# A change to a kernel

A Trainium2 kernel in raw Bass. Each change is traced through the code before it is run; then its result is given, and at the end why.

## The inputs

From the reference program:

~~~python
D_MODEL = 1024
BATCH = 1
SEQ = 512
DEPTH = 1
N_GROUPS = 4
GROUP_WIDTH = D_MODEL // N_GROUPS
HEAD_DIM = 64
GROUP_HEADS = GROUP_WIDTH // HEAD_DIM
CONV_CH = GROUP_WIDTH
CONV_WIDTH = 3
NSA_HEADS = GROUP_HEADS
CMP_LEN = 32
CMP_STRIDE = 16
SLC_LEN = 64
N_SLC = 16
WINDOW = 512
CMP_HIDDEN = GROUP_WIDTH
MLA_HEADS = GROUP_HEADS
Q_LORA = 3 * GROUP_WIDTH // 4
KV_LORA = GROUP_WIDTH // 2
NOPE_DIM = HEAD_DIM
ROPE_DIM = HEAD_DIM // 2
V_DIM = HEAD_DIM
ROPE_THETA = 10000.0
SB_HEADS = GROUP_HEADS
N_BUCKETS = 32
MAX_DISTANCE = 128
D_FF = 4 * D_MODEL
Q_BLOCK = 128
EPS = 1e-6
A_SIZES = [CONV_CH] * 3
NSA_SIZES = [NSA_HEADS * HEAD_DIM] + [HEAD_DIM] * 6 + [3 * NSA_HEADS]
MLA_SIZES = [Q_LORA, KV_LORA, ROPE_DIM]
SB_SIZES = [SB_HEADS * HEAD_DIM] * 3
IN_SIZES = A_SIZES + NSA_SIZES + MLA_SIZES + SB_SIZES
IN_COLS = sum(IN_SIZES)
f32 = jnp.float32
MEM_LEN = 256
HG_HEADS = 4
HG_KEY_DIM = 128
HG_VAL_DIM = 128
HG_KW = HG_HEADS * HG_KEY_DIM
HG_CHUNK = 64
def setup_inputs(seed=0):
    out = dict(first_inputs(seed))
    for name, value in second_inputs(seed + 1).items():
        if name != "x":
            out[name + "_2"] = value
    return out
def setup_inputs(seed=0):
    import zlib
    import numpy as np
    out = dict(_drawn_inputs(seed))
    spreads = {}
    factors = {'conv_b': 6.658,
     'nsa_q_norm': 8.0,
     'nsa_k_norm': 8.0,
     'mla_q_a_norm': 7.111,
     'mla_kv_norm': 5.164,
     'mla_q_norm': 7.855,
     'mla_k_norm': 7.165,
     'out_norm_w': 3.592,
     'norm2_w': 3.543,
     'norm_mix_2': 8.0,
     'lower_bounds_2': 8.0,
     'hg_norm_2': 8.0,
     'attn_sink_2': 8.0,
     'norm_mem_2': 8.0,
     'norm_mem_kv_2': 8.0,
     'norm_ffn_2': 20.468,
     'conv_b_2': 56.433,
     'final_norm_2': 8.039}
    for name, (base, spread) in spreads.items():
        noise = np.random.default_rng([zlib.crc32(name.encode()), seed]).standard_normal(out[name].shape)
        drawn = base * np.exp(spread * noise) if base else spread * noise
        out[name] = __import__('jax').numpy.asarray(drawn.astype(out[name].dtype))
    for name, factor in factors.items():
        out[name] = (out[name] * factor).astype(out[name].dtype)
    return out
~~~

## The kernel

This version passes the check below. Parts that the changes do not touch are left out, as marked.

~~~python
import math
from contextlib import ExitStack
import numpy as np
import concourse.bass as bass
from concourse import mybir
ALU = mybir.AluOpType
ACT = mybir.ActivationFunctionType
AX_X = mybir.AxisListType.X
F32 = mybir.dt.float32
F32R = mybir.dt.float32r
I32 = mybir.dt.int32
U32 = mybir.dt.uint32
P = 128
S = 512
D = 1024
TT = S // P
KT = D // P
# ... lines 18 to 32 left out
def make_consts():
    parts = {}
    eye = np.eye(P, dtype=np.float32)
    parts["ident"] = eye
    parts["ones"] = np.ones((P, P), np.float32)
    parts["blk64"] = np.kron(np.eye(2), np.ones((64, 64))).astype(np.float32)
    row, col = np.arange(P)[:, None], np.arange(P)[None, :]
    parts["suffix"] = (row >= col).astype(np.float32)
    parts["strict"] = (row < col).astype(np.float32)
    parts["neg_strict"] = np.where(row < col, 0, MASKED).astype(np.float32)
    j = np.arange(S)[None, :]
    parts["causal"] = np.where(j <= row + (S - P), 0, MASKED).astype(np.float32)
# ... lines 45 to 48 left out
    parts["turn96"] = turn[:, :96]
# ... lines 50 to 54 left out
    parts["cos96"], parts["sin96"] = cos96, sin96
    j = np.arange(3 * P)[None, :] - P
    parts["band"] = np.where(np.abs(j - row) <= P, 0, MASKED).astype(np.float32)
# ... lines 58 to 65 left out
    parts["turn16"] = turn
    parts["rate"] = rate
    for n in range(5):
        w = 1 << n
        same = (row // (2 * w)) == (col // (2 * w))
        parts[f"lv{n}"] = (same & ((row // w) != (col // w))).astype(np.float32)
    t = np.arange(S)[None, :] + 0 * row
    parts["carryf"] = (t % P != 0).astype(np.float32)
    parts["carryb"] = (t % P != P - 1).astype(np.float32)
    at, where = 0, {}
    for name, a in parts.items():
# ... lines 77 to 85 left out
    return np.ascontiguousarray(np.concatenate(list(parts.values()), 1)), where, hot
# ... lines 87 to 92 left out
def two_blocks(nc, A, out):
    consts, where, _ = make_consts()
    ctx = ExitStack()
    with ctx:
# ... lines 97 to 158 left out
        bank = [ctx.enter_context(nc.psum_tensor(f"bank{i}", [P, S], F32)) for i in range(8)]
# ... lines 160 to 221 left out
        exp_out = sem("exp_out")
        prob_out = sem("prob_out")
        trans_mm = sem("trans_mm")
        trans_act = sem("trans_act")
        trans_dve = sem("trans_dve")
        pv_mm = sem("pv_mm")
# ... lines 228 to 248 left out
        def load(name, *parts):
            load_at[name] = len(loads)
            loads.append(parts)
# ... lines 252 to 263 left out
        load("mem", (D, 0, cut(A["mem_2"][0], 0, 256, 0, D)))
# ... lines 265 to 329 left out
        def use_banks(*banks):
            turn_of["banks"], turn_of["next"] = banks, 0
        def plan(name, who, load_name=None, ends=False, in_bank=None):
            if in_bank is None:
                in_bank = turn_of["banks"][turn_of["next"] % len(turn_of["banks"])]
                turn_of["next"] += 1
            bank_at[name] = in_bank
            tile_before[name] = tile_in.get(in_bank)
            tile_in[in_bank] = name
            tile_at[name] = len(tiles)
            tiles.append((name, who))
            if ends:
                released[load_at[load_name]] = ("tile", len(tiles))
# ... lines 343 to 353 left out
        plan("cq0", "dve", in_bank=4)
        plan_bias(0, "strip")
        plan("cq1", "dve", in_bank=5)
# ... lines 357 to 381 left out
        for i in range(4):
            plan(f"m{i}", "act", "mem", i == 3)
# ... lines 384 to 388 left out
        plan("hid0", "dve", in_bank=6)
# ... lines 390 to 393 left out
        plan("hid1", "dve", in_bank=6)
        plan("s_k1", "dve")
        plan("vc", "dve", in_bank=2)
        plan("s_v0", "dve", in_bank=4)
        plan("svt0", "dve", in_bank=2)
        plan("s_v1", "dve", in_bank=4)
        plan("svt1", "dve", in_bank=2)
# ... lines 401 to 403 left out
        use_banks(2, 4)
        for m in range(8):
            plan(f"memk{m}", "act", f"mkv{m // 2}", m % 2 == 1)
        use_banks(4, 6)
        for i in range(4):
            plan(f"memv{i}", "dve", f"mkv{4 + i}", True)
        use_banks(0, 1, 2, 3)
# ... lines 411 to 416 left out
        def plan_down(name):
            for m in range(KT):
                plan(f"{name}{m}", "dve", in_bank=m if m >= 4 else None)
# ... lines 420 to 426 left out
        split("cq0", "m_q", 0)
        split("cq1", "m_q", P, 108)
        split("ckv", "m_kv", 0)
        split("nv", "m_kv", P)
        split("kcvc", "n_k", 0)
        split("kskw", "n_k", P)
        for t in ("n_q", "a_c", "a_u", "a_b", "s_q", "s_k", "s_v"):
            for i in range(2):
                split(f"{t}{i}", t, P * i)
        for m in range(8):
            split(f"wo{m}", f"out{m // 2}", (m % 2) * P)
        for m in range(32):
            split(f"up{m}", f"up{m // 2}", (m % 2) * P)
        split_rows("wd", "down", 32, "dn")
        for h in range(4):
            plan(f"qa{h}", "dve", f"p{10 + h // 2}", h % 2 == 1)
        plan("ka", "dve")
        plan("va", "dve", "p12", True)
        use_banks(0, 1)
        for h in range(4):
            plan(f"qr{h}", "dve", f"p{h // 2}", h % 2 == 1)
            if h == 0:
                plan("vat", "dve", in_bank=2)
        for g in range(8):
            plan(f"z{g}", "act", f"p{2 + g // 2}", g % 2 == 1)
        for h in range(4):
            plan(f"v{h}", "act", f"p{6 + h // 2}", h % 2 == 1)
            plan(f"vt{h}", "dve", in_bank=bank_at[f"v{h}"])
        for h in range(4):
            plan(f"g{h}", "dve", f"p{8 + h // 2}", h % 2 == 1)
        use_banks(4, 5)
        for m in range(8):
            plan(f"ga{m}", "act", f"ga{m // 2}", m % 2 == 1)
            plan(f"gr{m}", "act", f"gr{m // 2}", m % 2 == 1)
            plan(f"att{m}", "dve", f"ba{m // 2}", m % 2 == 1, in_bank=7)
        use_banks(0, 1, 2, 3)
        for m in range(8):
            plan(f"rec{m}", "dve", f"br{m // 4}", m % 4 == 3)
# ... lines 465 to 473 stand in the diff
            plan(f"u2_{2 * i}", "dve")
            plan(f"u2_{2 * i + 1}", "dve", f"u2_{i}", True)
        plan_down("d2n")
        for h in range(4):
            split(f"qa{h}", f"p{10 + h // 2}", (h % 2) * P)
        split("ka", "p12", 0)
        split("va", "p12", P)
        for n, first in (("qr", 0), ("z", 2), ("v", 6), ("g", 8)):
            for h in range(8 if n == "z" else 4):
                split(f"{n}{h}", f"p{first + h // 2}", (h % 2) * P)
        for m in range(8):
            for n in ("ga", "gr"):
                split(f"{n}{m}", f"{n}{m // 2}", (m % 2) * P)
        for n, load_name in (("mx", "mix"), ("memq", "mem_q"), ("memo", "mem_o")):
            for m in range(8):
                split(f"{n}{m}", f"{load_name}{m // 2}", (m % 2) * P)
        for i in range(11):
            for n in ("g2_", "u2_"):
                for j in range(2):
                    split(f"{n}{2 * i + j}", f"{n}{i}", j * P)
        split_rows("we", "d2_", 22, "d2n")
        def count(who, n):
            return sum(w == who for _, w in tiles[:n])
        def taken(eng, name):
            n = tile_at[name]
            who = tiles[n][1]
            eng.wait_ge(taken_act if who == "act" else taken_dve, count(who, n + 1))
        def open_tile(eng, name):
            if tile_before[name]:
                taken(eng, tile_before[name])
            return bank[bank_at[name]]
        def filled(eng, name):
            eng.wait_ge(tile_filled, tile_at[name] + 1)
            return bank[bank_at[name]]
        def wait_released(eng, i):
            kind, value = released[i]
            eng.wait_ge({"tile": tile_filled, "split": w_split, "cmp": cmp_read}[kind], value)
        def raw_part(name):
# ... lines 512 to 526 left out
        def round_weights(eng, upto):
            while next_part["act"] <= w_part_at[upto]:
# ... lines 529 to 531 left out
                if name not in LAST_PARTS and pair_at[name] >= PAIRS:
# ... lines 533 to 535 left out
                    else:
                        filled(eng, last)
# ... lines 538 to 540 left out
        def ahead(eng, name):
            i = min(w_part_at[name] + PAIRS, *(w_part_at[e] for e in PHASE_ENDS if w_part_at[e] >= w_part_at[name]))\
                if name not in PHASE_ENDS else w_part_at[name]
            round_weights(eng, part_names[i])
# ... lines 545 to 677 left out
        add_big("mem", xt, nt, "nmem")
# ... lines 679 to 694 left out
        def fin_sums(eng, src, first=False, last=False):
# ... lines 696 to 702 left out
        def fin_turn(eng, half, t, ks):
# ... lines 704 to 708 left out
            for k in ks:
                eng.wait_ge(fin_gained, 4 * half + k + 1)
                ins = nc.tensor.transpose(b[:, k * P:(k + 1) * P], ar(8 + 4 * half + k)[:, t * P:(t + 1) * P], ident)
            if KT // 2 - 1 in ks:
# ... lines 713 to 781 left out
        def gained_high(eng, name, k, last_tile=None):
# ... lines 783 to 793 left out
        def nt_free(eng, name, k):
            if k == KT - 1:
                filled(eng, name)
# ... lines 797 to 822 left out
            eng.wait_ge(part_high, split_src_at[name] + 1)
            nc.vector.tensor_tensor(low, src, high.bitcast(F32), ALU.subtract).then_inc(part_out, 1)
        def in_parts(eng, name):
            eng.wait_ge(part_out, split_src_at[name] + 1)
        def round_hidden(eng, name, parts, n, before, up, ready=None, then=None):
            for k in range(n):
                if k >= 8:
                    eng.wait_ge(hidden_used, before + k - 7)
                else:
                    nt_free(eng, f"{up}{n - 1}", k)
                if ready:
                    eng.wait_ge(ready, k + 1)
                else:
                    taken(eng, f"{up}{k}")
                part_round(eng, f"{name}{k}")
                if k == 3 and then:
                    then()
                if k >= 3:
                    round_weights(eng, f"{parts}{k - 1}")
            round_weights(eng, f"{parts}{n - 1}")
        units = []
        for hp in range(2):
            for h in (2 * hp, 2 * hp + 1):
                for qt in range(TT):
                    for kind in ("cmp", "slc", "win"):
                        units.append((kind, h, qt))
        N_NSA = len(units)
        for h in range(4):
            for qt in range(TT):
                units.append(("mla", h, qt))
        N_B1 = len(units)
        for h in range(8):
            for qt in range(TT):
                units.append(("gqa", h, qt))
        N_GQA = len(units)
        for h in range(4):
            for qt in range(TT):
                units.append(("mem", h, qt))
        N_ALL = len(units)
        B1_SCORE_BANK = (0, 1)
        GQA_SCORE_BANK = (2, 3)
        MEM_SCORE_BANK = (0, 1, 2, 4)
        TRANS_BANK = (3, 6)
        GQA_TRANS_BANK = (4, 6)
        OUT_BANK = (5, 7)
        def score_bank(u):
            if units[u][0] == "mem":
# ... lines 870 to 876 stand in the diff
            return GQA_TILES[n // 2] if n >= 0 and n % 2 == 0 and n // 2 < len(GQA_TILES) else None
        def key_tiles(u):
            kind, h, qt = units[u]
            if kind == "gqa":
                return list(range(max(0, qt - 1), min(TT - 1, qt + 1) + 1))
            if kind == "mem":
                return [0, 1]
            if kind == "cmp":
                return [0]
            return list(range(qt + 1))
        def width(u):
            return N_CMP if units[u][0] == "cmp" else P * len(key_tiles(u))
        def head_rows(h):
            return slice(64 * (h % 2), 64 * (h % 2) + 64)
        def pv_last(u):
            kind, h, qt = units[u]
            return kind not in ("cmp", "slc") and h % 2 == 1 and qt == TT - 1
        def out_group(u):
            kind, h, qt = units[u]
            return {"cmp": 0, "slc": 0, "win": 0, "mla": 2, "gqa": 6, "mem": 10}[kind] + (
                2 * h if kind == "mem" else h // 2)
        def scores(eng, u):
            kind, h, qt = units[u]
            if kind == "gqa":
                eng.wait_ge(score_sh, u - 1)
                if qt == 0 and h % 2 == 0:
# ... lines 903 to 908 stand in the diff
            w, qs = width(u), slice(qt * P, (qt + 1) * P)
            if kind in ("cmp", "slc", "win"):
                keys = {"cmp": kc, "slc": ar(KS2), "win": ar(KW2)}[kind][:, 0:w]
                last = nc.tensor.matmul(b[:, 0:w], query(h)[:, qs], keys, start=True, stop=True)
            elif kind == "mla":
                last = nc.tensor.matmul(b[:, 0:w], ar(MQ + h)[0:96, qs], ar(MK + h)[0:96, 0:w], start=True, stop=True)
            elif kind == "gqa":
                k0 = key_tiles(u)[0] * P
                last = nc.tensor.matmul(b[:, 0:w], ar(QA + h // 2)[:, qs], KA[2 * (h // 4) + h % 2][:, k0:k0 + w],
                                        start=True, stop=True)
            else:
                for i in range(2):
                    last = nc.tensor.matmul(b[:, 0:w], ar(MEMQ + 2 * h + i)[:, qs], mem_k[:, 2 * h + i, :],
                                            start=i == 0, stop=i == 1)
            last.then_inc(score_mm, 1)
        SCALE = {"cmp": 64 ** -0.5, "slc": 64 ** -0.5, "win": 64 ** -0.5, "mla": 96 ** -0.5, "gqa": 64 ** -0.5,
                 "mem": 256 ** -0.5}
        def prob_buffer(u):
            return (tile(prob, 0), tile(prob, 1), tile(sq, 2), tile(sq, 3))[u % 4]
        def prob_of(u):
            return prob_buffer(u)[:, 0:width(u)]
        def shift(eng, u):
            kind, h, qt = units[u]
            scale, w = SCALE[kind], width(u)
            b = score_bank(u)
            nm = nmax[:, u % 4:u % 4 + 1]
            eng.wait_ge(score_mm, u + 1)
            if u >= 4:
                eng.wait_ge(trans_mm, u - 3)
            if kind in ("cmp", "mem"):
                link(eng, "dve", nc.vector.tensor_reduce(nm, b[:, 0:w], AX_X, ALU.max))
                nc.vector.tensor_scalar(nm, nm, -scale, NO_KEY, ALU.mult, ALU.min).then_inc(score_sh, 1)
                return
            if kind in ("slc", "win"):
                add = strips[:, h * S + (TT - 1 - qt) * P:(h + 1) * S]
            elif kind == "mla":
                add = const("causal")[:, (TT - 1 - qt) * P:S]
            else:
                k0 = (key_tiles(u)[0] - qt + 1) * P
# ... lines 948 to 953 left out
        def exps(eng, u):
            kind, h, qt = units[u]
# ... lines 956 to 958 left out
            if kind in ("cmp", "mem"):
                nc.scalar.activation(prob_of(u), b[:, 0:width(u)], ACT.Exp, bias=nm, scale=SCALE[kind],
                                     accum_out=total).then_inc(exp_out, 1)
# ... lines 962 to 964 left out
            nc.scalar.activation(prob_of(u), prob_of(u), ACT.Exp, bias=nm, scale=-1.0,
                                 accum_out=total).then_inc(exp_out, 1)
        def normalise(eng, u):
            kind, h, qt = units[u]
            total, inv = rsum[:, u % 4:u % 4 + 1], rinv[:, u % 4:u % 4 + 1]
            eng.wait_ge(exp_out, u + 1)
# ... lines 971 to 975 left out
            if kind in ("cmp", "slc", "win"):
                g = 12 * qt + 3 * h + ("cmp", "slc", "win").index(kind)
# ... lines 978 to 1002 left out
        def values(eng, u):
            kind, h, qt = units[u]
            copied(eng, u)
            g = out_group(u)
            if kind == "mem":
                if qt == 0:
                    eng.wait_ge(head_out, g)
                for m in range(2):
                    for i in range(2):
                        last = nc.tensor.matmul(
                            bank[OUT_BANK[m]][:, qt * P:(qt + 1) * P], mem_v[:, i, (2 * h + m) * P:(2 * h + m + 1) * P],
# ... lines 1014 to 1016 left out
            if qt == 0 and h % 2 == 0 and kind in ("cmp", "mla", "gqa") and g >= 2:
                eng.wait_ge(head_out, g - 1)
            o = bank[OUT_BANK[g % 2]][:, qt * P:(qt + 1) * P]
            odd = h % 2
            first = qt == 0 and not odd and kind not in ("slc", "win")
# ... lines 1022 to 1034 left out
        def take_heads(eng, u, dst):
            eng.wait_ge(pv_mm, u + 1)
            g = out_group(u)
            if units[u][0] == "mem":
# ... lines 1039 to 1042 left out
        def attend_pe(eng, u0, u1, ahead_by=3, between=None):
            for u in range(u0, min(u0 + ahead_by, u1)):
                scores(eng, u)
            for u in range(u0, u1):
                if u + ahead_by < u1:
                    scores(eng, u + ahead_by)
                turn(eng, u)
                if u > u0:
                    values(eng, u - 1)
                if between:
                    between(eng, u)
            values(eng, u1 - 1)
        def attend_act(eng, u0, u1, pair_end, between=None):
            for u in range(u0, u1):
                exps(eng, u)
                if u > u0:
                    if (u - 1) % 2 == 0:
                        copy_turned(eng, u - 1)
                    if u - 2 >= u0:
                        pair_end(eng, u - 2)
                if between:
                    between(eng, u)
            if (u1 - 1) % 2 == 0:
                copy_turned(eng, u1 - 1)
            for u in range(max(u0, u1 - 2), u1):
                pair_end(eng, u)
        def attend_dve_early(eng, u0, u1, between=None):
# ... lines 1070 to 1072 left out
            for u in range(u0, u1):
# ... lines 1074 to 1079 left out
                if between:
                    between(eng, u)
        def attend_dve(eng, u0, u1, between=None):
            shift(eng, u0)
            shift(eng, u0 + 1)
            for u in range(u0, u1):
# ... lines 1086 to 1090 left out
                if between:
                    between(eng, u)
            if (u1 - 1) % 2:
                copy_turned(eng, u1 - 1)
        def pair_end_b1(eng, u):
            kind, h, qt = units[u]
            if kind in ("win", "mla") and h % 2 == 1 and qt == TT - 1:
# ... lines 1098 to 1112 left out
        def stick_sums(eng, h, between):
            eng.wait_ge(sb_sp, 4 * h + 4)
            for kt in range(TT):
# ... lines 1116 to 1125 left out
                between(eng, kt)
# ... lines 1127 to 1540 left out
        def _(eng):
# ... lines 1542 to 1594 left out
            filled(eng, "dn7")
# ... lines 1596 to 1603 left out
            for h in range(4):
                diagonal_keys(eng, h)
                for n in range(LEVELS):
                    level_sub(eng, h, n)
                    if (h, n) == (0, 1):
                        eng.wait_ge(pv_mm, N_GQA)
# ... lines 1610 to 1616 left out
            big_sum(eng, "mem")
            big_sum(eng, "ffn2")
        @block.tensor
        def _(eng):
# ... lines 1621 to 1633 left out
            def features(name, rows=P, big=None, parts=None, ks=range(KT)):
                if 0 in ks:
                    open_tile(eng, name)
                    eng.wait_ge(w_split, w_part_at[name] + 1)
                b = bank[bank_at[name]]
                high, low = part(w_high, name), part(w_low, name)
                for k in ks:
                    if big:
                        big_ready(eng, big, k)
                    if parts:
                        in_parts(eng, f"{parts}{k}")
                    if name == "qr0":
                        eng.wait_ge(mix_low, k + 1)
                    a_high, a_low = nt(k)
                    passes = ((high, a_high), (high, a_low), (low, a_high))
                    for n, (w, a) in enumerate(passes):
                        last = nc.tensor.matmul(b[0:rows, :], w[:, k, 0:rows], a, start=k == 0 and n == 0,
                                                stop=k == KT - 1 and n == 2)
                    if name in LAST_TILES and k < KT - 1:
                        last.then_inc(nt_read, 1)
                if KT - 1 in ks:
                    last.then_inc(tile_filled, 1)
# ... lines 1656 to 1671 left out
            def down(name, hidden_name, parts, n, between=None):
                banks = [open_tile(eng, f"{name}{m}") if m < 4 else bank[m] for m in range(KT)]
                def step(k, m):
                    (a_high, a_low), w = nt(k % 8), [part(x, f"{parts}{k}")[:, m, :] for x in (w_high, w_low)]
# ... lines 1676 to 1679 left out
                for k in range(n):
                    in_parts(eng, f"{hidden_name}{k}")
                    eng.wait_ge(w_split, w_part_at[f"{parts}{k}"] + 1)
# ... lines 1683 to 1686 left out
                for m in range(KT):
                    step(n - 2, m)
                    step(n - 1, m).then_inc(tile_filled, 1)
                    if between:
                        between(m)
# ... lines 1692 to 1735 left out
            def turn_memory():
                slot_ready(eng, "mem")
                mem_tok = slot("mem").rearrange("p (t d) -> p t d", d=D)
# ... lines 1739 to 1744 left out
            def features_and_compress(name, kv, half):
# ... lines 1746 to 1751 left out
                for k in range(KT):
                    features(name, ks=(k,))
# ... lines 1754 to 1761 left out
            features("cq0", big="in1", ks=(0, 1))
# ... lines 1763 to 1766 left out
            features("cq0", big="in1", ks=(2, 3))
            square_sum(eng, 4)
            features("cq1", 108, ks=range(4))
            square_sum(eng, 5)
            features("cq0", big="in1", ks=range(4, 8))
# ... lines 1772 to 1774 left out
            features("cq1", 108, ks=range(4, 8))
# ... lines 1776 to 1781 left out
            features("ckv")
# ... lines 1783 to 1790 left out
            features("nv")
            bias_tables(1, "fwd")
            norm_sums(eng, "ckv")
            features("kcvc")
            bias_tables(2, "strip")
            turn_tokens(eng, "nvt", "nv", ar(MK))
            features("kskw")
# ... lines 1798 to 1800 left out
            features("n_q0")
# ... lines 1802 to 1805 left out
            features("n_q1")
# ... lines 1807 to 1811 left out
            features("a_c0")
# ... lines 1813 to 1816 left out
            features("a_c1")
# ... lines 1818 to 1820 left out
            features("a_u0")
            turn_query(2)
            norm_sums(eng, "mk1")
            features("a_u1")
# ... lines 1825 to 1833 left out
            features("s_q0")
# ... lines 1835 to 1847 left out
            features("s_k1")
# ... lines 1849 to 1882 left out
            def mem_key_pair(eng, u):
                if u < 8:
                    features(f"s_v{u // 4}", ks=range(2 * (u % 4), 2 * (u % 4) + 2))
# ... lines 1886 to 1894 left out
            attend_pe(eng, 0, N_B1, ahead_by=2, between=mem_key_pair)
# ... lines 1896 to 1911 left out
            features("wo0", parts="y", ks=range(6))
            norm_sums(eng, "y3")
            features("wo1", parts="y", ks=range(6))
            for m in range(2):
                features(f"wo{m}", parts="y", ks=(6, 7))
            for m in range(2, 8):
                features(f"wo{m}")
            for m in range(32):
                features(f"up{m}", big="ffn1" if m == 0 else None)
# ... lines 1921 to 1923 left out
            for h in range(4):
                features(f"qa{h}", big="mix" if h == 0 else None)
                if h == 0:
                    big_total(eng, "mix")
            features("ka")
            features("va")
            eng.wait_ge(const2_in, 16)
            for i in range(5):
                features(f"qr{i}" if i < 4 else "z0")
# ... lines 1933 to 1941 left out
            def half_tile(eng, u):
# ... lines 1943 to 1951 left out
                for late in range(2):
                    name = gqa_tile(u, late)
                    if name:
                        features(name, ks=range(4 * late, 4 * late + 4))
            attend_pe(eng, N_B1, N_GQA, ahead_by=2, between=half_tile)
# ... lines 1957 to 1964 left out
                                       start=k == 0, stop=k == 3)
                if k == 3:
                    ins.then_inc(tile_filled, 1)
            for h in range(4):
                for i in range(8):
                    level_scores(eng, h, i)
                    if i in (3, 5):
                        rec_turn_keys(eng, 2 * h + i // 5)
                    if i in (4, 6):
                        rec_updates(eng, 2 * h + i // 6)
                    m = 2 * h + i // 4
                    features(f"{('ga', 'gr')[i // 2 % 2]}{m}", ks=range(4 * (i % 2), 4 * (i % 2) + 4))
                    att_branch(m, i % 4)
                    if i == 0 and h:
                        rec_values(eng, h - 1)
                    if i == 3 and h:
                        rec_total(eng, h - 1)
            rec_values(eng, 3)
            def rec_branch(m, k):
                if k == 0:
                    slot_ready(eng, f"br{m // 4}")
                    open_tile(eng, f"rec{m}")
                eng.wait_ge(rec_gated, k + 1)
                at = 512 * k + (m % 4) * P
                ins = nc.tensor.matmul(bank[bank_at[f"rec{m}"]][:, :], slot(f"br{m // 4}")[:, at:at + P], ar(QH + k),
                                       start=k == 0, stop=k == 3)
                if k == 3:
                    ins.then_inc(tile_filled, 1)
            for m in range(4):
                for k in range(3):
                    rec_branch(m, k)
                if m == 0:
                    rec_total(eng, 3)
            for m in range(4):
                rec_branch(m, 3)
            for m in range(4, 8):
                for k in range(4):
# ... lines 2002 to 2017 stand in the diff
                        features(f"{n}{2 * i + j}", big="ffn2" if (i, n, j) == (0, "g2_", 0) else None)
                        if (i, n, j) == (0, "g2_", 0):
                            big_total(eng, "ffn2")
            def first_half(m):
                if m == 6:
                    for t in range(TT):
                        fin_turn(eng, 0, t, range(4))
            down("d2n", "e", "we", 22, first_half)
            eng.wait_ge(fin_sq, 7)
            fin_sums(eng, tile(sq, 2), first=True)
            for t in range(3):
                fin_turn(eng, 1, t, range(3))
            eng.wait_ge(fin_add, 6)
            fin_sums(eng, acc)
            eng.wait_ge(fin_sq, 8)
            fin_sums(eng, tile(sq, 3), last=True)
            for t in range(3):
                fin_turn(eng, 1, t, (3,))
            fin_turn(eng, 1, 3, range(4))
        @block.scalar
        def _(eng):
            nc.scalar.preload_act_table_set("natural_log_exp_and_others")
            def take(name, dst, rows=P, w=S, func=ACT.Copy, scale=1.0, bias=0.0):
                b = filled(eng, name)
                nc.scalar.activation(dst, b[0:rows, 0:w], func, scale=scale, bias=bias).then_inc(taken_act, 1)
            for k in range(2):
                taken(eng, f"x{k}")
                big_square(eng, "in1", k)
            round_weights(eng, "cq0")
            eng.wait_ge(cols_out, 1)
            for k in range(4):
                taken(eng, f"x{k}")
                gained_high(eng, "in1", k)
                if k == 1:
                    round_weights(eng, "cq1")
            for k in range(2, 4):
                big_square(eng, "in1", k)
# ... lines 2055 to 2059 left out
            ahead(eng, "cq0")
            ahead(eng, "cq1")
            taken(eng, "cq1")
            norm_squares(eng, "cq")
            ahead(eng, "ckv")
# ... lines 2065 to 2068 left out
            ahead(eng, "nv")
            norm_factor(eng, "ckv")
            ahead(eng, "kcvc")
            ahead(eng, "kskw")
# ... lines 2073 to 2076 left out
            ahead(eng, "n_q0")
# ... lines 2078 to 2082 left out
            ahead(eng, "n_q1")
# ... lines 2084 to 2088 left out
            ahead(eng, "a_c0")
# ... lines 2090 to 2092 left out
            ahead(eng, "a_c1")
# ... lines 2094 to 2101 left out
            ahead(eng, "a_u0")
            norm_squares(eng, "mk2")
            norm_factor(eng, "mk1")
            ahead(eng, "a_u1")
# ... lines 2106 to 2110 left out
            ahead(eng, "a_b0")
# ... lines 2112 to 2114 left out
            def hidden_exp(kv):
                b = filled(eng, f"hid{kv}")
# ... lines 2117 to 2120 left out
            ahead(eng, "a_b1")
# ... lines 2122 to 2124 left out
            ahead(eng, "s_q0")
            norm_squares(eng, "mq2")
            norm_factor(eng, "mq1")
            ahead(eng, "s_q1")
# ... lines 2129 to 2133 left out
            ahead(eng, "s_k0")
# ... lines 2135 to 2140 left out
            ahead(eng, "s_k1")
# ... lines 2142 to 2147 left out
            attend_act(eng, 0, N_B1, pair_end_b1, take_mem_k)
# ... lines 2149 to 2170 left out
            filled(eng, "memv3")
# ... lines 2172 to 2177 left out
            def big_norm(name, tile_name, parts=None, keep_ahead=False, then=None):
                for k in range(KT):
                    if keep_ahead:
                        ahead(eng, f"{tile_name}{k}")
                    if k == 6 and parts:
                        round_weights(eng, parts)
# ... lines 2184 to 2188 left out
            def big_norm_behind(name, tile_name, first):
                for k in range(KT - 1):
                    ahead(eng, f"{tile_name}{k}")
# ... lines 2192 to 2195 left out
                ahead(eng, f"{tile_name}7")
# ... lines 2197 to 2199 left out
                filled(eng, first)
                ahead(eng, first)
                big_factor(eng, name)
            big_norm_behind("ffn1", "wo", "up0")
            def square_up(m):
                filled(eng, f"up{m}")
                ahead(eng, f"up{m}")
# ... lines 2207 to 2230 left out
            filled(eng, "dn7")
# ... lines 2232 to 2236 left out
            filled(eng, "qa0")
            ahead(eng, "qa0")
            big_factor(eng, "mix")
            for h in range(1, 4):
                ahead(eng, f"qa{h}")
            ahead(eng, "ka")
            for k in range(KT):
                mix_high_again(eng, k)
            ahead(eng, "va")
            def sigmoid_of(name, dst, done):
                b = filled(eng, name)
# ... lines 2248 to 2250 left out
                ahead(eng, name)
# ... lines 2252 to 2254 left out
            def out_of_tile(eng, u):
# ... lines 2256 to 2261 left out
                elif name[0] == "v":
# ... lines 2263 to 2265 left out
                    ahead(eng, name)
                else:
                    sigmoid_of(name, ar(GR + i), g_exp)
            def pair_end_gqa(eng, u):
                _, h, qt = units[u]
                if h % 2 == 1 and qt == TT - 1:
                    take_heads(eng, u, ar(QA + h // 2))
            def tile_and_first_levels(eng, u):
                out_of_tile(eng, u)
                if u in (N_GQA - 7, N_GQA - 6):
                    rec_log(eng, u - N_GQA + 7)
                if u == N_GQA - 3:
                    level_exps(eng, 0, 0)
            attend_act(eng, N_B1, N_GQA, pair_end_gqa, tile_and_first_levels)
            def gate_tile(name, dst, n):
# ... lines 2281 to 2284 left out
                ahead(eng, name)
# ... lines 2286 to 2291 left out
                    eng.wait_ge(ends_out, 2 * ((m + 1) // 2))
                gate_tile(f"gr{m}", gate_at(m), 2 * m + 1)
            for h in range(4):
                for n in range(LEVELS):
                    if h or n:
                        level_exps(eng, h, n)
                    if n == 0 and h:
                        gate_rec(2 * h - 1)
                    if n == 1:
                        if h:
                            rec_take(h - 1)
                        rec_end_exp(eng, 2 * h)
                    if n == 2:
                        gate_tile(f"ga{2 * h}", merge_at(2 * h), 4 * h)
                        if h:
                            rec_square(eng, h - 1)
                        if h + 1 < 4:
                            rec_log(eng, 2 * h + 2)
                            rec_log(eng, 2 * h + 3)
                    if n == 3:
                        rec_copy_keys(eng, 2 * h)
                        rec_end_exp(eng, 2 * h + 1)
                    if n == 4:
                        if h:
                            rec_factor(eng, h - 1)
                        gate_rec(2 * h)
                    if n == 5:
                        rec_copy_keys(eng, 2 * h + 1)
                    if n == 6:
                        gate_tile(f"ga{2 * h + 1}", merge_at(2 * h + 1), 4 * h + 2)
                block_keep(eng, h, 6)
                block_keep(eng, h, 7)
            gate_rec(7)
            rec_take(3)
            rec_square(eng, 3)
            round_weights(eng, "mx1")
            rec_factor(eng, 3)
            for k in range(8):
# ... lines 2330 to 2338 stand in the diff
                    take_heads(eng, u, [ar(2 * h), ar(2 * h + 1)])
# ... lines 2340 to 2346 stand in the diff
            for m in range(22):
                filled(eng, f"g2_{m}")
                ahead(eng, f"g2_{m}")
                if m % 2:
                    for i in (m - 1, m):
                        eng.wait_ge(conv2_out, i + 1)
                        if i >= 2:
                            taken(eng, f"u2_{i - 2}")
                        nc.scalar.activation(conv_e[i % 2], conv_c[i % 2], ACT.Silu).then_inc(conv2_silu, 1)
                    for i in (m - 1, m):
                        if i < 21:
                            ahead(eng, f"u2_{i}")
            nc.scalar.preload_act_table_set("natural_log_exp_and_others")
            round_hidden(eng, "e", "we", 22, 30, "u2_", None, lambda: ahead(eng, "u2_21"))
            for k in range(KT):
                fin_square(eng, k)
            fin_factor(eng)
            eng.wait_ge(fin_rb, 1)
            for t in range(TT):
                eng.wait_ge(fin_mm, t + 1)
                nc.scalar.activation(ar(2 * t), bank[bank_at[FIN_BANK[0, t]]][:, :], ACT.Copy,
                                     scale=token_rb[:, t:t + 1]).then_inc(fin_act, 1)
        @block.vector
        def _(eng):
            nc.vector.memset(eps_col, EPS)
            nc.vector.memset(rel_rep[32:33], MASKED)
            nc.vector.memset(one_col, 1.0)
            nc.vector.memset(ar(24)[:, 0:2 * P], 0.0).then_inc(cols_zero, 1)
            def take(name, dst, rows=P, w=S):
                b = filled(eng, name)
                nc.vector.tensor_copy(dst, b[0:rows, 0:w]).then_inc(taken_dve, 1)
            for k in range(4):
                take(f"x{k}", xt(k))
            eng.wait_ge(cols_turned, 1)
            nc.vector.tensor_copy(col_sb[:, 0:KT], bank[7][:, 0:KT]).then_inc(cols_out, 1)
            eng.wait_ge(cols_out, 1)
            split_on_dve(eng, 0)
            next_part["dve"] = w_part_at["wo0"]
# ... lines 2385 to 2401 left out
            def take_normed(name, dst, rows=P):
                b = filled(eng, name)
                nc.vector.tensor_tensor(dst, b[0:rows, :], in_rb[0:rows, :], ALU.mult).then_inc(taken_dve, 1)
            def take_query(name, dst):
                b = filled(eng, name)
                nc.vector.scalar_tensor_tensor(dst, b[:, :], 0.125, in_rb[:, :], ALU.mult, ALU.mult).then_inc(taken_dve, 1)
            def take_raw_pairs():
                b = filled(eng, "kcvc")
# ... lines 2410 to 2429 left out
            def gated_conv(i):
                b = filled(eng, f"a_u{i}")
# ... lines 2432 to 2443 left out
            def conv_gate(i):
                b = filled(eng, f"a_b{i}")
# ... lines 2446 to 2456 left out
            def hidden_silu(kv):
                b = filled(eng, f"hid{kv}")
# ... lines 2459 to 2504 left out
            for i in range(2):
                b = filled(eng, f"mv{i}")
# ... lines 2507 to 2528 left out
            take_query("s_q0", ar(SQT))
            norm_apply(eng, "mq1")
            take_query("s_q1", ar(SQT + 1))
# ... lines 2532 to 2543 left out
            def normalise_memory(eng, u):
                if u in (4, 8):
                    take_normed(f"s_v{u // 4 - 1}", sv_raw[u // 4 - 1])
                if u - 1 in STICK_TURN_AT:
                    i = STICK_TURN_AT.index(u - 1)
                    b = filled(eng, f"svt{i}")
# ... lines 2550 to 2576 left out
            def add_to_residual(name, k):
                b = filled(eng, name)
# ... lines 2579 to 2628 left out
            def relu_of(m):
                b = filled(eng, f"up{m}")
# ... lines 2631 to 2662 left out
            for i in range(5):
                name, dst = (f"qa{i}", ar(QA + i)) if i < 4 else ("ka", ar(K_RAW))
                b = filled(eng, name)
# ... lines 2666 to 2675 left out
            def silu_of(h, name, dst, exp_done):
                b = filled(eng, f"{name}{h}")
# ... lines 2678 to 2681 left out
            b = filled(eng, "va")
# ... lines 2683 to 2700 left out
            for i in range(4):
                rope_of(i)
                silu_of(i, "qr", QH, qr_exp)
                if i == 0:
                    b = filled(eng, "vat")
# ... lines 2706 to 2710 left out
            def rest_of_tile(eng, u):
# ... lines 2712 to 2720 left out
                elif name:
                    h = int(name[1:])
                    b = filled(eng, f"vt{h}")
# ... lines 2724 to 2727 left out
                if u == N_GQA - 9:
                    eng.wait_ge(f_out, 5)
                if u in (N_GQA - 9, N_GQA - 8):
                    rec_floor(eng, u - N_GQA + 9)
                if u in (N_GQA - 6, N_GQA - 5):
                    rec_scan(eng, u - N_GQA + 6)
                if u == N_GQA - 1:
                    level_mul(eng, 0, 0)
            attend_dve_early(eng, N_B1, N_GQA, rest_of_tile)
            eng.wait_ge(f_out, 8)
            def att_gate(m):
                b = filled(eng, f"att{m}")
# ... lines 2740 to 2745 left out
                    if n < DVE_LEVELS:
                        level_keep(eng, h, n)
                    if n == 0 and h:
                        att_gate(2 * h - 1)
                    if n == 1:
                        split_on_dve(eng, w_part_at[f"gr{2 * h}"])
                        rec_end_mul(eng, 2 * h)
                    if n == 2 and h + 1 < 4:
                        rec_floor(eng, 2 * h + 2)
                        rec_floor(eng, 2 * h + 3)
                    if n == 3:
                        split_on_dve(eng, w_part_at[f"ga{2 * h + 1}"])
                    if n == 4:
                        rec_end_mul(eng, 2 * h + 1)
                        att_gate(2 * h)
                        rec_states(eng, 2 * h)
                    if n == 5:
                        split_on_dve(eng, w_part_at[f"gr{2 * h + 1}"])
                        if h + 1 < 4:
                            rec_scan(eng, 2 * h + 2)
                            rec_scan(eng, 2 * h + 3)
                        if h:
                            rec_gate(eng, h - 1)
                    if n == 6:
                        rec_states(eng, 2 * h + 1)
                        if h + 1 < 4:
                            split_on_dve(eng, w_part_at[f"ga{2 * h + 2}"])
            att_gate(7)
            split_on_dve(eng, w_part_at["mx1"])
            rec_gate(eng, 3)
            for m in range(8):
                b = filled(eng, f"rec{m}")
                eng.wait_ge(gate_sig, 2 * m + 2)
                dve.tensor_tensor(gate_at(m), b[:, :], gate_at(m), ALU.mult).then_inc(taken_dve, 1)
                taken(eng, f"rec{m}")
                dve.tensor_tensor(merge_at(m), merge_at(m), gate_at(m), ALU.add).then_inc(merged, 1)
                if m:
# ... lines 2783 to 2794 stand in the diff
                        part_rest(eng, f"o{2 * h - 2 + i}")
            attend_dve(eng, N_GQA, N_ALL, rests_of_head)
            part_rest(eng, "o6")
            part_rest(eng, "o7")
            add_and_split("ffn2", "memo")
            for p in padded:
                dve.memset(p[:, 0:1], 0.0)
                last = dve.memset(p[:, S + 1:S + 2], 0.0)
            last.then_inc(pads, 1)
            def conv2(m):
                g, c = padded[m % 2], conv_c[m % 2]
                b = filled(eng, f"g2_{m}")
                eng.wait_ge(big_rb, big_at["ffn2"] + 1)
                if m >= 2:
                    eng.wait_ge(conv2_out, m - 1)
                dve.tensor_tensor(g[:, 1:S + 1], b[:, :], rb[:, 0:S], ALU.mult).then_inc(taken_dve, 1)
                taken(eng, f"g2_{m}")
                w = [col("cw2", 22 * j + m) for j in range(3)]
                link(eng, "dve", dve.tensor_scalar(c, g[:, 0:S], w[0], col("cb2", m), ALU.mult, ALU.add))
                link(eng, "dve", dve.scalar_tensor_tensor(c, g[:, 1:S + 1], w[1], c, ALU.mult, ALU.add))
                dve.scalar_tensor_tensor(c, g[:, 2:S + 2], w[2], c, ALU.mult, ALU.add).then_inc(conv2_out, 1)
            for i in range(11):
                for m in (2 * i, 2 * i + 1):
                    conv2(m)
                    low_ahead(eng, f"g2_{m}")
                for m in (2 * i, 2 * i + 1):
                    x = conv_e[m % 2]
                    eng.wait_ge(conv2_silu, m + 1)
                    link(eng, "dve", dve.tensor_tensor(x, x, rb[:, 0:S], ALU.mult))
                    if m == 21:
                        for k in range(4):
                            part_rest(eng, f"e{k}")
                    b = filled(eng, f"u2_{m}")
                    dve.tensor_tensor(ar(m), x, b[:, :], ALU.mult).then_inc(taken_dve, 1)
                    low_ahead(eng, f"u2_{m}")
            for k in range(4, 22):
                split_on_dve(eng, w_part_at[f"we{k - 2}"])
# ... lines 2832 to 2862 left out
~~~

## The check

Each version is built for the chip and then run in the instruction-level simulator with its race detector on. The run must end, and the outputs must be finite and agree with the reference within bounds. A version can fail by a data race, a semaphore race, a deadlock, NaN or inf, wrong values, a read of memory that it has not written, or a refusal by the build. The simulator fills memory that was never written with NaN and refuses most reads of bytes that still belong to an earlier tile.

## Change 1, to the kernel above

~~~diff
--- before.py
+++ after.py
@@ -465,9 +465,10 @@
         for m in range(8):
             plan(f"mx{m}", "dve")
         for m in range(8):
-            plan(f"memq{m}", "dve", f"mem_q{m // 2}", m % 2 == 1)
+            plan(f"memq{m}", "dve", f"mem_q{m // 2}", m % 2 == 1, in_bank=6 if m == 7 else None)
+        use_banks(1, 2, 3, 0)
         for m in range(8):
-            plan(f"memo{m}", "dve")
+            plan(f"memo{m}", "dve", in_bank=6 if m == 0 else None)
         for i in range(11):
             plan(f"g2_{2 * i}", "dve")
             plan(f"g2_{2 * i + 1}", "dve", f"g2_{i}", True)
@@ -870,7 +871,18 @@
                 return bank[MEM_SCORE_BANK[u % 4]]
             return bank[(GQA_SCORE_BANK if units[u][0] == "gqa" else B1_SCORE_BANK)[u % 2]]
         def trans_bank(u):
+            if units[u][0] == "mem":
+                return bank[3][:, 256 * (u % 2):256 * (u % 2) + 256]
             return bank[(GQA_TRANS_BANK if units[u][0] == "gqa" else TRANS_BANK)[u % 2]]
+        MEM_FILL = 3
+        def mem_fill(u):
+            n = u - N_GQA - MEM_FILL
+            if 0 <= n < 4:
+                return "memq7", (2 * n, 2 * n + 1)
+            n = u - N_GQA - 11
+            if 0 <= n < 4:
+                return "memo0", (n,)
+            return None
         GQA_TILES = [*(f"z{g}" for g in range(1, 8)), *(f"v{i}" for i in range(4)), *(f"g{h}" for h in range(4))]
         def gqa_tile(u, late):
             n = u - N_B1 - late
@@ -903,6 +915,8 @@
                     eng.wait_ge(rope2, 2 + h // 2)
             elif kind == "mem":
                 eng.wait_ge(exp_out, u - 3)
+                if h == 3 and qt == 0:
+                    taken(eng, "memq7")
             elif u >= 2:
                 eng.wait_ge(exp_out, u - 1)
             b = score_bank(u)
@@ -2002,16 +2016,21 @@
                     rec_branch(m, k)
             for m in range(8):
                 features(f"mx{m}", parts="g" if m == 0 else None)
-            for m in range(8):
+            for m in range(7):
                 features(f"memq{m}", big="mem" if m == 0 else None)
                 if m == 0:
                     big_total(eng, "mem")
-            taken(eng, "memq7")
+            taken(eng, "memq6")
             eng.wait_ge(mem_back, 32)
-            attend_pe(eng, N_GQA, N_ALL)
+            def fill_unit(eng, u):
+                if mem_fill(u):
+                    name, ks = mem_fill(u)
+                    features(name, parts="o" if name == "memo0" else None, ks=ks)
+            attend_pe(eng, N_GQA, N_ALL, between=fill_unit)
             eng.wait_ge(head_out, 18)
-            for m in range(8):
-                features(f"memo{m}", parts="o" if m == 0 else None)
+            features("memo0", parts="o", ks=range(4, 8))
+            for m in range(1, 8):
+                features(f"memo{m}")
             for i in range(11):
                 for n in ("g2_", "u2_"):
                     for j in range(2):
@@ -2330,9 +2349,13 @@
                 eng.wait_ge(merged, k + 1)
                 part_round(eng, f"g{k}")
             big_norm_behind("mem", "mx", "memq0")
-            for m in range(8):
+            for m in range(7):
                 filled(eng, f"memq{m}")
                 ahead(eng, f"memq{m}")
+            def round_after_fill(eng, u):
+                if u == N_GQA + MEM_FILL + 5:
+                    filled(eng, "memq7")
+                    ahead(eng, "memq7")
             def pair_end_mem(eng, u):
                 _, h, qt = units[u]
                 if qt == TT - 1:
@@ -2340,7 +2363,7 @@
                     eng.wait_ge(head_out, 12 + 2 * h)
                     for i in range(2):
                         part_round(eng, f"o{2 * h + i}")
-            attend_act(eng, N_GQA, N_ALL, pair_end_mem)
+            attend_act(eng, N_GQA, N_ALL, pair_end_mem, round_after_fill)
             big_norm_behind("ffn2", "memo", "g2_0")
             nc.scalar.preload_act_table_set("silu_and_others")
             eng.wait_ge(pads, 1)
@@ -2783,12 +2806,16 @@
                     part_rest(eng, f"g{m - 1}")
             part_rest(eng, "g7")
             add_and_split("mem", "mx")
-            for m in range(8):
+            def take_query(m):
                 b = filled(eng, f"memq{m}")
                 eng.wait_ge(big_rb, big_at["mem"] + 1)
                 dve.tensor_tensor(ar(MEMQ + m), b[:, :], rb[:, 0:S], ALU.mult).then_inc(taken_dve, 1)
                 low_ahead(eng, f"memq{m}")
+            for m in range(7):
+                take_query(m)
             def rests_of_head(eng, u):
+                if u == N_GQA + MEM_FILL + 4:
+                    take_query(7)
                 _, h, qt = units[u]
                 if h and qt == TT - 2:
                     for i in range(2):
~~~

### Trace

1. The hunks in order:
   - Plan: memq7 goes to bank 6, `use_banks(1, 2, 3, 0)` follows, and memo0 goes to bank 6.
   - `trans_bank`: a mem unit uses a 256-column half of bank 3, where it used banks 3 and 6. `mem_fill` and `MEM_FILL` are new.
   - `scores`: `taken(eng, "memq7")` is added at h 3, qt 0.
   - Tensor stream: memq7 and half of memo0 move into the attention loop, and the entry wait becomes memq6.
   - Scalar stream: `filled` and `ahead` of memq7 move to local unit 8.
   - `attend_act` receives the callback `round_after_fill`.
   - Vector stream: `take_query(7)` moves to local unit 7.

   Units below are counted from N_GQA, 0 to 15.

2. Bank plan. After `use_banks(0, 1, 2, 3)`, rec0..7 and mx0..7 take 16 turns, so memq0..6 land in 0,1,2,3,0,1,2. memq7 takes 6 without a turn. Then memo0 is in 6, memo1..7 are in 1,2,3,0,1,2,3, and g2_0 is in 0, as before. The 44 g2/u2 tiles and d2n keep their banks. The order in `tiles` is unchanged, and tensor fills memq7, memo0, memo1 in that order, so each `filled` count still names the right tile.

3. Fill trips. `mem_fill` gives memq7 k = (0,1), (2,3), (4,5), (6,7) at units 3, 4, 5, 6. memo0 gets k = 0, 1, 2, 3 at units 11..14, and k = 4..7 after the loop. `start` is at k 0 and `stop` at k 7, each once. Does anything else start an accumulation in bank 6 meanwhile? Scores use 0, 1, 2, 4, values use 5 and 7, and transposes now use 3. No other write falls in bank 6.

4. Does the new user of `nt` lose its input? memq7 reads nt(0), nt(1) at unit 3. Scalar rounds o0, o1 after `take_heads` of unit 3, which runs `eng.wait_ge(pv_mm, u + 1)`. `values` of unit 3 is issued at tensor unit 4, after those matmuls, and the Trainium skill's TensorE page says MATMULs complete in program order. o2, o3 hang on unit 7 and o4, o5 on unit 11, while memq7's reads end at unit 6. The low parts follow the high ones through `part_high`. This closes.

5. memo0's input: k 0 and k 1 need o0, o1, whose rest is at vector unit 6. k 2 and k 3 need o2, o3, at vector unit 10. Tensor asks at 11..14 through `in_parts`. o4..o7 are asked for only after the loop, where `head_out` 18 is also waited.

6. memq7's query: `take_query(7)` runs at vector unit 7. Its first reader is `scores` of unit 12, issued at tensor unit 9, where `taken(eng, "memq7")` stands. Earlier heads read MEMQ + 0..5, covered by `taken(eng, "memq6")`. `rb` still holds mem's factor until ffn2.

7. Is there a cycle? Vector unit 7 waits for memq7 filled, which is tensor unit 6. That needs prob 6 and the copy of unit 5, both before vector's unit-7 callback if each vector trip copies the previous odd unit. `low_ahead` there can need scalar's rounding of memo1, which scalar does at unit 8 after `exps` of 8. That needs shift 8, which the two-ahead start places at vector unit 6. Tensor unit 9 then needs `taken` memq7, which is reached. Scalar's `pair_end` of 6 does nothing, since qt is 2. No cycle appears in the printed lines. The loop body at 1086 to 1090, PHASE_ENDS, and `low_ahead` are left out.

8. Weights of memq7: scalar's `ahead` of memq6 reaches past it as long as PAIRS is at least 1, so the `w_split` wait at unit 3 is met. memo0 is rounded by `ahead` of memq6 as well, before the loop, as PAIRS is 2. This is first needed at unit 11.

9. Now the transposes. Unit u writes `bank[3][:, 256 * (u % 2):...]`. Width is 2 x 128 = 256 columns, so the two halves fit without byte overlap. The bank is [P, 512] fp32, so both halves lie in one 2 KiB bank on all four quadrants. Previously units of different parity used banks 3 and 6.

10. Who reads bank 3 while tensor writes it? Take u = 1. Tensor runs `turn(eng, 1)` and only afterwards `values(eng, 0)`, whose first wait is `copied(eng, u)`. So the printed tensor order takes the wait for the copy of unit 0 after the write for unit 1. Scalar runs `exps(eng, 1)` and then `copy_turned(eng, 0)`, reading columns 0..255. Vector's normalise of 1 waits only `exp_out`, which rises before that copy starts, and its result is what `turn` of 1 consumes. Scalar's copy of 0 and tensor's transposes of 1 into columns 256..511 are both released by that same event.

11. Could an unseen wait inside `turn` close it? A two-bank scheme needs only the copy of u - 2, already taken by `values` of u - 2 in the previous trip. The diff adds none for u - 1. The body of `turn` is left out, so this rests on the printed `attend_pe` order.

12. Do disjoint columns save it? The Trainium skill's PSUM page says no: two engines on one bank x quadrant collide even at disjoint columns, and it asks for guarding by bank. The odd case is alike: vector copies unit 1 while tensor may transpose unit 2. Vector's and scalar's copies of neighbouring units may meet in the bank as well. The pattern recurs across 16 units.

13. Do the transposes damage the waiting half? The skill says they clear bits and not data, and nothing accumulates in bank 3. So the bytes would be right if bank sharing were tolerated.

14. Weighing. The fill schedule, counts, `nt` reuse and bank 6 hold up, and no deadlock shows. The fault met first is step 10: tensor's write and the scalar or vector read share bank 3 with nothing printed ordering them. Unseen waits, or a check that compares bytes only, would let the version pass. The forecast is a PSUM bank conflict in the memory attention.

Verdict before the run: it fails with a data race (chance of passing: 42 in 100).

### Result

The version failed with a data race.

~~~text
PsumBankConflict: PSUM bank conflict (core 0): PE WRITE(bank3) and the earlier Activation READ(bank3) both use PSUM bank 3, partitions 0-31, and nothing orders them: the earlier instruction is Activation instruction #900 and engine PE is only synchronized with Activation instructions through #899.
Prior Instruction I-11108 : ACT Activation wait:S[pv_mm]>=95 out=[dt.float32@prob_t_set:[[1024, 128], [1, 256]]] in=[dt.float32@bank3_set:[[512, 128], [1, 256]], 0, 1, 0] func=ActivationFunctionType.Copy  update:S[trans_act]++1
Current Instruction I-6750 :  PE Matmult wait:S[trans_dve]>=48 out=[dt.float32@bank3_set+256:[[512, 128], [1, 128]]] in=[dt.float32@const_sb_set:[[2400, 128], [1, 128]], dt.float32@prob_set+512:[[1024, 128], [1, 128]]] start_tensor_calc=True stop_tensor_calc=True is_transpose=True tile_size=(128, 128) tile_position=(0, 0) 
~~~

## Trying a fix

Steps 10 to 12 found this. The Activation READ(bank3) waiting `pv_mm` >= 95 is the copy of local unit 0; the PE write at bank3+256, waiting only `trans_dve` >= 48, is unit 1's transpose. The repair tried here orders each copy before the next transpose; in this plan the other banks are occupied.

~~~diff
--- before.py
+++ after.py
@@ -1061,4 +1061,6 @@
                 if u + ahead_by < u1:
                     scores(eng, u + ahead_by)
+                if u > u0 and units[u][0] == "mem":
+                    copied(eng, u - 1)
                 turn(eng, u)
                 if u > u0:
~~~

Each memory transpose now follows the preceding unit's copy, and its own copy follows the transpose, so no two engines meet in bank 3, for even or odd units. The copy of u - 1 needs scores already issued and no turn of u, so a cycle is unlikely, though the vector loop body is left out. The remaining risk is a later fault in memq7's or memo0's fills, weight rounding or bank 6, which the stop at unit 1 hid. Chance of passing: 77 in 100.

The patched version passed the check.

The run confirms that one wait in each memory unit after the first orders copy and transpose in bank 3, and that no second fault trips the check; it was not run on a chip. The patch cures the fault and keeps the whole change. It gives up the overlap of a unit's transposes with the preceding unit's copy. Calling `values(eng, u - 1)` before `turn(eng, u)` for memory units would carry the same wait. The argument for the patch rests partly on lines that are not printed, among them the body of the vector loop and the bodies of `copied`, `turn` and `copy_turned`.

## Why change 1 failed

The deciding rule, from the message and the skill's PSUM page, is that two engines on one bank and quadrant need an order, even at disjoint columns. The page makes this a hardware error with wrong reads, so on a chip the kernel would be expected to raise that error and read wrong data whenever the two overlap. Before the change, neighbouring units alternated between banks 3 and 6, so the wait for the copy of unit u - 2 was enough.

The trace in hindsight. The forecast was right. Step 10, with the bank rule of step 12, decided it.

Step 10 is false in "both released by that same event": I-11108 carries its own wait, `pv_mm>=95`. Its "waits only `exp_out`" rests on the left-out rest of `normalise`.

The result settles step 11's doubt about an unseen wait in `turn`, and step 14's about a check by bytes only. Steps 7 and 8 lean on left-out code. The patched version keeps the fill, the rounding, `take_query(7)` and the scores of unit 12 at tensor unit 9, and it ran to the end, which agrees with both steps. Step 12's meeting of two copies is closed there as well: a unit's transposes, which its own copy must follow, now come after the preceding copy.

To carry over. When a double buffer in PSUM is moved from two banks to two halves of one bank, check that any two accesses by different engines that share a quadrant of that bank are ordered, reads as well as writes and whichever half they use. A wait for unit u - 2 alone does not order the neighbouring units.
